# A change to a kernel

A Trainium2 kernel in raw Bass. Each change is traced through the code before it is run; then its result is given, and at the end why.

## The inputs

From the reference program:

~~~python
D_MODEL = 1024
BATCH = 1
SEQ = 256
DEPTH = 2
N_HEADS = 8
HEAD_DIM = D_MODEL // N_HEADS
ROT_DIM = HEAD_DIM // 4
ROPE_THETA = 500000.0
D_FF = ((8 * D_MODEL // 3 + 255) // 256) * 256
MOBA_BLOCK = 256
MOBA_TOPK = 3
MOBA_Q_CHUNK = 64
SB_Q_BLOCK = 128
N_A_LAYERS = DEPTH // 2
N_B_LAYERS = DEPTH - N_A_LAYERS
DEEPNORM_ALPHA = (2.0 * DEPTH) ** 0.25
DEEPNORM_BETA = (8.0 * DEPTH) ** -0.25
LN_EPS = 1e-5
N_SUB = 3
NEG_INF = -1e30
kernel_name = 'yoco_moba_stickbreak_macaron_deepnorm_adaln'
_drawn_inputs = setup_inputs
def setup_inputs(seed: int = 0) -> dict:
    key = jax.random.key(seed)
    ks = jax.random.split(key, 14)
    d, f = D_MODEL, D_FF
    nrm = jax.random.normal
    return {
        'x': nrm(ks[0], (BATCH, SEQ, d), jnp.float32),
        'c': nrm(ks[1], (BATCH, d), jnp.float32),
        'w_ada': nrm(ks[2], (DEPTH, d, 3 * N_SUB * d), jnp.float32) * (0.1 * d ** -0.5),
        'b_ada': nrm(ks[3], (DEPTH, 3 * N_SUB * d), jnp.float32) * 0.01,
        'ln_g': 1.0 + 0.02 * nrm(ks[4], (DEPTH, N_SUB, d), jnp.float32),
        'ln_b': 0.02 * nrm(ks[5], (DEPTH, N_SUB, d), jnp.float32),
        'w_ffn_in': nrm(ks[6], (DEPTH, 2, d, 2 * f), jnp.float32) * d ** -0.5,
        'w_ffn_out': nrm(ks[7], (DEPTH, 2, f, d), jnp.float32) * (f ** -0.5 * DEEPNORM_BETA),
        'w_qkv_a': nrm(ks[8], (N_A_LAYERS, d, 3 * d), jnp.float32) * d ** -0.5,
        'w_q_b': nrm(ks[9], (N_B_LAYERS, d, d), jnp.float32) * d ** -0.5,
        'w_kv_ada': nrm(ks[10], (d, 2 * d), jnp.float32) * (0.1 * d ** -0.5),
        'b_kv_ada': nrm(ks[11], (2 * d,), jnp.float32) * 0.01,
        'w_kv_b': nrm(ks[12], (d, 2 * d), jnp.float32) * d ** -0.5,
        'w_o': nrm(ks[13], (DEPTH, d, d), jnp.float32) * (d ** -0.5 * DEEPNORM_BETA),
    }
def setup_inputs(seed=0):
    import zlib
    import numpy as np
    out = dict(_drawn_inputs(seed))
    spreads = {}
    factors = {'b_ada': 8.0, 'b_kv_ada': 8.0}
    for name, (base, spread) in spreads.items():
        noise = np.random.default_rng([zlib.crc32(name.encode()), seed]).standard_normal(out[name].shape)
        drawn = base * np.exp(spread * noise) if base else spread * noise
        out[name] = __import__('jax').numpy.asarray(drawn.astype(out[name].dtype))
    for name, factor in factors.items():
        out[name] = (out[name] * factor).astype(out[name].dtype)
    return out
~~~

## The kernel

This version passes the check below. Parts that the changes do not touch are left out, as marked.

~~~python
from contextlib import ExitStack
import numpy as np
import concourse.bass as bass
from concourse import mybir
F32 = mybir.dt.float32
F32R = mybir.dt.float32r
BF16 = mybir.dt.bfloat16
ACT = mybir.ActivationFunctionType
ALU = mybir.AluOpType
AX = mybir.AxisListType
P = 128
D = 1024
SEQ = 256
KT = D // P
TT = SEQ // P
HEADS = 8
DH = D // HEADS
ROT = DH // 4
DFF = 2816
STEPS = DFF // 256
# ... lines 21 to 24 left out
CH = 2048
RAW = 5
STAGED = 8
SPL = 5
MODS = 9
# ... lines 30 to 42 left out
KV = 2
ORDER = [(0, 0), (0, 1), (0, 3), (0, 4), (0, 6), (0, 7), (0, 2), (0, 5),
         (KV, 0), (KV, 1), (1, 0), (1, 1), (0, 8),
         (1, 3), (1, 4), (1, 6), (1, 7), (1, 2), (1, 5), (1, 8)]
UNITS = len(ORDER)
BIAS_AT = [{0: 0, KV: MODS, 1: MODS + 2}[layer] + j for layer, j in ORDER]
def unit(layer, j):
    return ORDER.index((layer, j))
H_OF = [(unit(0, 0), unit(0, 1), None),
# ... lines 52 to 54 left out
        (unit(1, 0), unit(1, 1), None),
        (unit(1, 3), unit(1, 4), 3),
# ... lines 57 to 65 stand in the diff
C_ALL = 768
NORM_OF_FFN = [0, 2, 3, 5]
LAST_CHUNK = [N_FFN[0] + FFN_CHUNKS - 1, N_WO[0] + 3, N_FFN[1] + FFN_CHUNKS - 1,
              N_FFN[2] + FFN_CHUNKS - 1, N_WO[1] + 3, N_FFN[3] + FFN_CHUNKS - 1]
# ... lines 70 to 75 stand in the diff
PAIRS = IN_PAIR[0] + QKV_PAIRS + IN_PAIR[1] + KV_PAIRS + IN_PAIR[2] + Q_PAIRS + IN_PAIR[3]
PROJECTIONS = QKV_PAIRS + KV_PAIRS + Q_PAIRS
# ... lines 78 to 89 stand in the diff
    USE_ORDER += [list(range(N_QKV, N_FFN[1])), list(range(N_KV, N_FFN[2])), list(range(N_Q, N_FFN[3])), []][_f]
def used(n):
    return USE_ORDER.index(n) + 1
# ... lines 93 to 100 left out
def build(nc, x, c, w_ada, b_ada, ln_g, ln_b, w_ffn_in, w_ffn_out, w_qkv_a, w_q_b,
          w_kv_ada, b_kv_ada, w_kv_b, w_o, consts, out):
    ctx = ExitStack()
    with ctx:
        def sb(name, shape, dt=F32):
            return ctx.enter_context(nc.sbuf_tensor(name, shape, dt))
        def sem(name):
            return ctx.enter_context(nc.semaphore(name))
        raw = sb("raw", [P, RAW, CH])
        w_hi = sb("w_hi", [P, SPL, CH], F32R)
        w_lo = sb("w_lo", [P, SPL, CH], F32R)
        ada = sb("ada", [P, 2, 1024])
        acc = sb("acc", [P, 1024])
        x_sb = sb("x_sb", [P, TT, D])
# ... lines 115 to 119 left out
        tmp = sb("tmp", [P, 1536])
# ... lines 121 to 124 left out
        qT = sb("qT", [P, HEADS, SEQ])
        kT = sb("kT", [P, HEADS, SEQ])
        v_sb = sb("v_sb", [P, TT, D])
        cst = sb("cst", [P, C_ALL])
        modT = sb("modT", [P, UNITS, KT])
        coef = sb("coef", [P, len(H_OF), 2, KT])
        rowsT = sb("rowsT", [P, 256])
        cond = sb("cond", [P, 8])
        total = sb("total", [P, 2 * TT])
        nmean = sb("nmean", [P, TT])
        sq = sb("sq", [P, TT])
# ... lines 136 to 141 stand in the diff
        mx = sb("mx", [P, HEADS, 2])
        nmx = sb("nmx", [P, HEADS, 2])
        rs = sb("rs", [P, HEADS, 2])
# ... lines 145 to 151 stand in the diff
        strict = cst[:, C_STRICT:C_STRICT + P]
        keep = cst[:, C_KEEP:C_KEEP + P]
# ... lines 154 to 156 left out
        silu_t = [tmp[:, 1024:1280], tmp[:, 0:256]]
        a_full = [tmp[:, 1280:1536], tmp[:, 256:512]]
# ... lines 159 to 166 left out
        psum = ctx.enter_context(nc.psum_tensor("psum", [P, 8, 512], F32))
        gu = [psum[:, 0, :], psum[:, 1, :]]
        misc = [psum[:, 2, :], psum[:, 3, :]]
        misc2 = psum[:, 2:4, :].rearrange("p b n -> p (b n)")
        y = [psum[:, 4 + i, :] for i in range(4)]
        y_tok = [psum[:, 4 + 2 * t:6 + 2 * t, :].rearrange("p b n -> p (b n)") for t in range(TT)]
        raw_in = [sem(f"raw_in{i}") for i in range(RAW)]
        w_hi_ready = sem("w_hi_ready")
# ... lines 175 to 190 stand in the diff
        cond_ready = sem("cond_ready")
# ... lines 192 to 194 left out
        turned = sem("turned")
        h_act = sem("h_act")
        h_dve = sem("h_dve")
        h_hi_ready = sem("h_hi_ready")
        h_lo_ready = sem("h_lo_ready")
        coef_ready = sem("coef_ready")
        silu_ready = sem("silu_ready")
        a_ready = sem("a_ready")
        a_hi_ready = sem("a_hi_ready")
        a_lo_ready = sem("a_lo_ready")
        gate_ready = sem("gate_ready")
        first_tile = sem("first_tile")
        a_turned = sem("a_turned")
        tile_kept = sem("tile_kept")
# ... lines 209 to 240 left out
        def ada_view(w):
            return w.rearrange("(p k) n -> p k n", k=8)
        def inner_chunk(slot, w, start, half):
            to = slot.rearrange("p (k g n) -> p k g n", k=4, g=2)
            rows = rows_by_tile(w)[:, 4 * half:4 * half + 4, :]
            return [(to[:, :, g, :], rows[:, :, start + g * DFF:start + g * DFF + 256]) for g in range(2)]
        def columns_chunk(slot, w, start, half):
            to = slot.rearrange("p (k n) -> p k n", k=4)
            rows = rows_by_tile(w)[:, 4 * half:4 * half + 4, start:start + 512]
            return [(to[:, 2 * i:2 * i + 2, :], rows[:, 2 * i:2 * i + 2, :]) for i in range(2)]
        def rows_chunk(slot, w, start):
# ... lines 252 to 262 stand in the diff
            return w_hi[:, SPLIT[n][0], :]
# ... lines 264 to 266 left out
        def _(sp):
# ... lines 268 to 275 stand in the diff
                w_in, w_out = w_ffn_in[f // 2, f % 2], w_ffn_out[f // 2, f % 2]
# ... lines 277 to 283 stand in the diff
                    if f == 0 and s == 2:
                        sp.dma_start(cst[:, P:], consts[:, P:]).then_inc(cst_in, 16)
                o = out_chunk(f, STEPS - 1)
                load(o, rows_chunk(slot_of(o), w_out, DFF - 256))
            def load_pairs(pairs, w, starts):
                for n, start in zip(pairs, starts):
                    for half in range(2):
                        load(n + half, columns_chunk(slot_of(n + half), w, start, half))
            def load_wo(layer):
                for j in range(4):
# ... lines 294 to 311 stand in the diff
            load_ffn(1)
            load_pairs(KV_PAIRS, w_kv_b, (D, 0, 512, D + 512))
# ... lines 314 to 317 left out
            for t in range(TT):
                for half in range(2):
                    sp.wait_ge(x_ready, 2 * 5 + 2 * t + half + 1)
                    cols = slice(half * (D // 2), (half + 1) * (D // 2))
                    sp.dma_start(out[0, t * P:(t + 1) * P, cols], x_sb[:, t, cols]).then_inc(out_done, 16)
            sp.wait_ge(out_done, 64)
        @block.gpsimd
        def _(pool):
            def load_unit(u):
# ... lines 327 to 336 left out
                for row in range(8):
                    pool.wait_ge(acc_steps, 8 * u + row - 1)
                    pool.dma_start(ada[:, row % 2, :], ada_view(w)[:, row, j * D:(j + 1) * D])\
                        .then_inc(ada_in[row % 2], 16)
            for u in range(STAGED // 4, UNITS):
                load_unit(u)
        def inner_part(s, t, low):
# ... lines 344 to 354 stand in the diff
                bank, at = y[2 * (1 - t) + pair % 2], (k % 2 + 2 * (pair // 2)) * P
            else:
                bank, at = ((misc + y[0:2]) if t == 0 else (y[2:4] + misc))[pair], (k % 2) * P
# ... lines 358 to 364 left out
        def step_count(f, s, t):
            return 2 * STEPS * f + 2 * s + t + 1
        def wait_tile(engine, n, t):
# ... lines 368 to 374 stand in the diff
                act.wait_ge(raw_in[n % RAW], 32 * (n // RAW + 1))
                if SPLIT[n][1] is not None:
                    act.wait_ge(w_used, used(SPLIT[n][1]))
# ... lines 378 to 397 stand in the diff
                    split_hi(n + 3 * s + 3)
                    silu(f, s, 1)
# ... lines 400 to 413 left out
                if f < 3:
                    split_hi(n + 3 * s + 4)
                keep_gate(NORM_OF_FFN[f])
# ... lines 417 to 423 stand in the diff
                                                accum_out=modT[:, bass.ds(u, 1), k:k + 1].rearrange("p a k -> p (a k)"))
                last.then_inc(mod_ready, 1)
            def load_ln_rows(i):
                if i:
                    act.wait_ge(x_ready, 2 * i)
# ... lines 429 to 440 stand in the diff
                last.then_inc(h_act, 1)
            def h_hi(i, t, pair):
# ... lines 443 to 453 stand in the diff
                                     accum_out=sq[:, t:t + 1]).then_inc(sq_ready, 1)
# ... lines 455 to 474 left out
            def keep_tile(n, t):
                wait_tile(act, n, t)
                nc.scalar.activation(q_tok[t], gu[t], ACT.Copy).then_inc(tile_kept, 1)
            def keep_heads(n, t, side, group, scale=1.0):
                act.wait_ge(tile_turned, tile_count(TURNED, n, t))
# ... lines 480 to 486 left out
            for block_, row, b, first, rows in ((0, 0, b_ada[0], 0, 72), (0, 72, b_kv_ada, 0, 8),
                                                (1, 0, b_kv_ada, 8, 8), (1, 8, b_ada[1], 0, 72)):
                act.dma_start(tmp[row:row + rows, (2 + block_) * P:(3 + block_) * P],
                              b.rearrange("(k p) -> k p", p=P)[first:first + rows, :]).then_inc(rows_in, 16)
            act.wait_ge(c_in, 16)
# ... lines 492 to 502 stand in the diff
            q0, k0, q1, k1, v0, v1 = QKV_PAIRS
# ... lines 504 to 511 left out
            def keep_probT(h):
                act.wait_ge(probT_ready, h + 1)
                nc.scalar.activation(qT[:, h, :], y[2 + h % 2][:, 0:SEQ], ACT.Copy)
                nc.scalar.activation(kT[:, h, 0:P], y[2 + h % 2][:, SEQ:384], ACT.Copy).then_inc(probT_kept, 1)
# ... lines 516 to 660 left out
        def _(dve):
            steps = [0]
            def own(instruction):
                steps[0] += 1
                instruction.then_inc(dve_step, 1)
                dve.wait_ge(dve_step, steps[0])
            def split_lo(n):
# ... lines 668 to 701 stand in the diff
                a, b = coef[:, i, 0, :], coef[:, i, 1, :]
                both = modT[:, shift:scale + 1, :]
                own(nc.vector.tensor_tensor(both, both, biasT[:, BIAS_AT[shift]:BIAS_AT[scale] + 1, :], ALU.add))
                if norm_i is None:
                    nc.vector.tensor_copy(b, modT[:, shift, :])
                    nc.vector.tensor_scalar_add(a, modT[:, scale, :], 1.0).then_inc(coef_ready, 1)
                    return
                g_t = lnT[:, 0, norm_i * KT:(norm_i + 1) * KT]
                b_t = lnT[:, 1, norm_i * KT:(norm_i + 1) * KT]
                own(nc.vector.scalar_tensor_tensor(out=b, in0=modT[:, scale, :], scalar=1.0, in1=b_t,
                                                   op0=ALU.add, op1=ALU.mult))
                own(nc.vector.tensor_tensor(b, b, modT[:, shift, :], ALU.add))
                nc.vector.scalar_tensor_tensor(out=a, in0=modT[:, scale, :], scalar=1.0, in1=g_t,
# ... lines 715 to 724 stand in the diff
                def quarter(s, t):
                    at = 2 * s + t - 1
# ... lines 727 to 743 stand in the diff
                        x_shifted(norm_before, s - 2)
                    quarter(s, 0)
# ... lines 746 to 761 left out
                inner(f, s, 1)
                if f < 3:
# ... lines 764 to 786 stand in the diff
                else:
                    dve.wait_ge(y_ready, 3 * i + 2 * t + half + 1)
                cols = slice(half * (D // 2), (half + 1) * (D // 2))
# ... lines 790 to 793 left out
            def mean(t):
                nc.vector.tensor_scalar(nmean[:, t:t + 1], total[:, 2 * t:2 * t + 1], total[:, 2 * t + 1:2 * t + 2],
                                        -1.0 / D, ALU.add, ALU.mult).then_inc(mean_ready, 1)
# ... lines 797 to 803 left out
            def x_scaled(i, t):
                dve.wait_ge(ln_row_in, 32 * (i + 1))
                dve.wait_ge(xn_ready, 4 * i + 2 * t + 2)
                nc.vector.tensor_tensor(x_sb[:, t, :], z[:, t, :], g_row[:, :], ALU.mult).then_inc(x_scaled_done, 1)
# ... lines 808 to 823 left out
            def last_norm(i):
# ... lines 825 to 827 left out
                def scaled(t):
# ... lines 829 to 831 left out
                    for half in range(2):
                        cols = slice(half * (D // 2), (half + 1) * (D // 2))
                        nc.vector.scalar_tensor_tensor(out=x_sb[:, t, cols], in0=x_sb[:, t, cols],
                                                       scalar=rstd[:, t:t + 1], in1=b_row[:, cols],
                                                       op0=ALU.mult, op1=ALU.add).then_inc(x_ready, 1)
# ... lines 837 to 850 left out
            def keep_yT(layer, h):
# ... lines 852 to 878 stand in the diff
            q0, k0, q1, k1, v0, v1 = QKV_PAIRS
            def rope(pair, t):
                dve.wait_ge(tile_kept, tile_count(PROJECTIONS, pair, t))
# ... lines 882 to 884 left out
                wide = [P, 4, ROT]
# ... lines 886 to 1027 left out
        def _(pe):
            def three(dst, stat, mov, start, stop):
                (s_hi, s_lo), (m_hi, m_lo) = stat, mov
                nc.tensor.matmul(dst, s_hi, m_hi, start=start, stop=False)
# ... lines 1032 to 1038 stand in the diff
                return hi_of(n)[:, at:at + 512], lo_of(n)[:, at:at + 512]
            def h_tok(k, t):
                return hT_hi[:, k, t * P:(t + 1) * P], hT_lo[:, k, t * P:(t + 1) * P]
            def turn_normed(i, t):
                for half in range(2):
                    pe.wait_ge(xn_ready, 4 * i + 2 * t + half + 1)
                    for k in range(4 * half, 4 * half + 4):
                        last = nc.tensor.transpose(turn_place(H_AFTER_NORM[i], t, k), z[:, t, k * P:(k + 1) * P], ident)
                    last.then_inc(turned, 1)
            def turn_x(i, t):
# ... lines 1049 to 1059 stand in the diff
                for half in range(2):
                    last = nc.tensor.matmul(misc[half], neg_ones[:, :], acc[:, half * 512:(half + 1) * 512],
                                            start=True, stop=True)
                last.then_inc(unit_out, 1)
            def stay_busy(times):
                for _ in range(times):
                    nc.tensor.matmul(gu[0], zeros[:, 0:P], zeros[:, :], start=True, stop=True)
            def wide(n, t, h=None, between=(None, None)):
                at_k, other = between
                for k in range(KT):
                    if k == at_k:
                        other()
                    if k % 4 == 0:
# ... lines 1073 to 1084 stand in the diff
                        hi, lo = operand(j, t)
                        m, dst = w_rows(n, j, half), y[2 * t + half]
                        nc.tensor.matmul(dst, hi, m[0], start=first and j == 0, stop=False)
                        nc.tensor.matmul(dst, hi, m[1], start=False, stop=False)
                        end = nc.tensor.matmul(dst, lo, m[0], start=False, stop=last and j == 1)
                return end
            def last_rows(chunks, operands, ready, i, between=None):
                for half in range(2):
                    for c in (1, 2):
                        if half == 0:
                            pe.wait_ge(w_lo_ready, chunks[c] + 1)
# ... lines 1096 to 1106 left out
                for c in range(3):
                    add_rows(chunks[c], operands[c], 1, (1,), last=c == 2).then_inc(w_used, 1)
            def lead(n, i):
                wide(n, 0, H_AFTER_NORM[i], between=(6, lambda: turn_normed(i, 1)))
# ... lines 1111 to 1117 stand in the diff
            def inner_done(f, s, t):
# ... lines 1119 to 1133 stand in the diff
                    if first_unit is not None and s % 2 == 1 and 1 < s < STEPS - 1:
                        pe.wait_ge(mod_ready, kept(first_unit + (s - 1) // 2 - 1))
# ... lines 1136 to 1143 left out
                    pe.wait_ge(w_lo_ready, o + 1)
# ... lines 1145 to 1184 left out
            def output_rows(layer, j, tiles=(0, 1)):
                pe.wait_ge(yT_lo_ready, HEADS * layer + 2 * j + 2)
                pe.wait_ge(w_lo_ready, N_WO[layer] + j + 1)
                for t in tiles:
                    end = add_rows(N_WO[layer] + j, heads_pair(j), t, first=j == 0)
                if t == 1:
                    end.then_inc(w_used, 1)
# ... lines 1192 to 1195 left out
            pe.wait_ge(cst_in, 16)
            pe.wait_ge(rows_in, 96)
            for r in range(2):
                last = nc.tensor.transpose(misc[1][:, 48 * r:48 * r + 48], tmp[0:48, r * P:(r + 1) * P],
                                           ident[0:48, 0:48])
            for block_ in range(2):
                last = nc.tensor.transpose(misc[1][:, 96 + 80 * block_:176 + 80 * block_],
# ... lines 1203 to 1219 stand in the diff
                if h >= 2:
                    pe.wait_ge(exp_done, h - 1)
# ... lines 1222 to 1226 left out
            def turn_probs(h):
# ... lines 1228 to 1233 left out
                last.then_inc(probT_ready, 1)
# ... lines 1235 to 1350 left out
    row, col = np.arange(P)[:, None], np.arange(P)[None, :]
# ... lines 1352 to 1357 left out
    half = ROT // 2
# ... lines 1359 to 1361 left out
        for at in (ROT * t, ROT * t + half):
# ... lines 1363 to 1381 left out
~~~

## The check

Each version is built for the chip and then run in the instruction-level simulator with its race detector on. The run must end, and the outputs must be finite and agree with the reference within bounds. A version can fail by a data race, a semaphore race, a deadlock, NaN or inf, wrong values, a read of memory that it has not written, or a refusal by the build. The simulator fills memory that was never written with NaN and refuses most reads of bytes that still belong to an earlier tile.

## Change 1, to the kernel above

~~~diff
--- before.py
+++ after.py
@@ -57,9 +57,9 @@
         (unit(1, 6), unit(1, 7), 4)]
 GATE_OF = [unit(0, 2), unit(0, 5), unit(0, 8), unit(1, 2), unit(1, 5), unit(1, 8)]
 def kept(u):
-    return sum(v not in GATE_OF for v in range(u + 1))
+    return sum(v not in GATE_OF for v in range(2, u + 1))
 FIRST_UNIT = [unit(0, 3), unit(KV, 0), unit(1, 3), None]
-START_PRODUCTS = (24, 24)
+START_PRODUCTS = (12, 10, 12, 10)
 GATE_W = [0.5, 1.0, 0.5, 0.5, 1.0, 0.5]
 C_ID, C_TRI, C_CAUSAL, C_STRICT, C_KEEP, C_COS, C_SIN = (
     0, 128, 256, 384, 512, 640, 704)
@@ -70,6 +70,7 @@
 H_OF_FFN = [0, 2, 4, 6]
 H_AFTER_NORM = [1, 2, 3, 5, 6]
 IN_PAIR = [[N_FFN[f] + (3 * s - 1 if s else 0) for s in range(STEPS)] for f in range(4)]
+IN_PAIR[0][1] = 1
 QKV_PAIRS = [N_QKV + 2 * i for i in range(6)]
 KV_PAIRS = [N_KV + 2 * i for i in range(4)]
 Q_PAIRS = [N_Q + 2 * i for i in range(2)]
@@ -78,12 +79,17 @@
 TURNED = QKV_PAIRS[:4] + KV_PAIRS[1:3] + Q_PAIRS
 def tile_count(pairs, n, t):
     return 2 * pairs.index(n) + t + 1
+def half_of(n, half):
+    return n + (2 if n < 2 else 1) * half
 def out_chunk(f, s):
     return N_FFN[f] + (3 * s + 4 if s < STEPS - 1 else FFN_CHUNKS - 1)
 USE_ORDER = []
 for _f in range(4):
     for _s in range(STEPS):
-        USE_ORDER += [IN_PAIR[_f][_s], IN_PAIR[_f][_s] + 1]
+        if _f == 0 and _s < 2:
+            USE_ORDER += [2 * _s, 2 * _s + 1]
+        else:
+            USE_ORDER += [IN_PAIR[_f][_s], IN_PAIR[_f][_s] + 1]
         if 1 <= _s <= STEPS - 3:
             USE_ORDER.append(out_chunk(_f, _s - 1))
     USE_ORDER += [out_chunk(_f, STEPS - 3 + i) for i in range(3)]
@@ -136,6 +142,7 @@
         sd = sb("sd", [P, TT])
         rstd = sb("rstd", [P, TT])
         neg_ones = sb("neg_ones", [P, P])
+        one = sb("one", [P, 1])
         zeros = sb("zeros", [P, 512], BF16)
         masks = sb("masks", [P, 3, P], BF16)
         eps_t = sb("eps_t", [P, 1])
@@ -145,7 +152,7 @@
         rinv = sb("rinv", [P, HEADS, 2])
         lnT = rowsT[:, 0:96].rearrange("p (r n) -> p r n", r=2)
         biasT = rowsT[:, 96:256].rearrange("p (u k) -> p u k", k=KT)
-        acc0 = tmp[:, 512:1536]
+        acc0 = tmp[:, 1024:1536]
         ident = cst[:, C_ID:C_ID + P]
         tri = cst[:, C_TRI:C_TRI + P]
         causal = cst[:, C_CAUSAL:C_CAUSAL + P]
@@ -175,16 +182,17 @@
         w_lo_ready = sem("w_lo_ready")
         w_used = sem("w_used")
         ada_in = [sem(f"ada_in{i}") for i in range(2)]
-        staged_in = [sem(f"staged_in{i}") for i in range(STAGED + 1)]
+        staged_in = [sem(f"staged_in{i}") for i in range(STAGED + 2)]
+        staged_used = sem("staged_used")
+        start_sums = sem("start_sums")
         bias_in = sem("bias_in")
         gate_cleared = sem("gate_cleared")
         acc_steps = sem("acc_steps")
         unit_out = sem("unit_out")
         mod_ready = sem("mod_ready")
-        second_half_kept = sem("second_half_kept")
         masks_ready = sem("masks_ready")
         cst_in = sem("cst_in")
-        x_in = sem("x_in")
+        x_in = [sem(f"x_in{t}") for t in range(TT)]
         c_in = sem("c_in")
         rows_in = sem("rows_in")
         set_up = sem("set_up")
@@ -252,11 +260,8 @@
             to = slot.rearrange("p (j n) -> p j n", j=2)
             return [(to[:, j:j + 1, :], rows_by_tile(w[start + j * P:start + (j + 1) * P, :])) for j in range(2)]
         def staged(m):
-            if m < 3:
-                return (qT, kT, v_sb)[m][:, :, :].rearrange("p a n -> p (a n)").rearrange("p (k n) -> p k n", k=2)
-            if m < 7:
-                return raw[:, m - 2, :].rearrange("p (k n) -> p k n", k=2)
-            return ada[:, :, :]
+            place = (qT, kT, v_sb)[m % 4][:, :, :].rearrange("p a n -> p (a n)") if m % 4 < 3 else raw[:, 4, :]
+            return place.rearrange("p (r n) -> p r n", r=4)
         def slot_of(n):
             return raw[:, n % RAW, :]
         def hi_of(n):
@@ -268,8 +273,8 @@
             def load(n, parts):
                 if n >= RAW:
                     sp.wait_ge(w_lo_ready, n - RAW + 1)
-                elif n >= 1:
-                    sp.wait_ge(acc_steps, 2 * (n + 2) + 2)
+                elif n == 4:
+                    sp.wait_ge(acc_steps, 16)
                 for dst, src in parts:
                     sp.dma_start(dst, src).then_inc(raw_in[n % RAW], 16)
             def load_ffn(f):
@@ -277,7 +282,8 @@
                 for s in range(STEPS):
                     n = IN_PAIR[f][s]
                     for half in range(2):
-                        load(n + half, inner_chunk(slot_of(n + half), w_in, 256 * s, half))
+                        if n > 1:
+                            load(n + half, inner_chunk(slot_of(n + half), w_in, 256 * s, half))
                     if s:
                         o = out_chunk(f, s - 1)
                         load(o, rows_chunk(slot_of(o), w_out, 256 * (s - 1)))
@@ -294,18 +300,37 @@
                     n = N_WO[layer] + j
                     load(n, rows_chunk(slot_of(n), w_o[layer], 256 * j))
             sp.dma_start(cond[:, :], c.rearrange("a (p k) -> p (a k)", k=8)).then_inc(c_in, 16)
-            for m in range(STAGED):
-                dst = staged(m)
-                src = ada_view(w_ada[0])[:, 2 * (m % 4):2 * (m % 4) + 2, D * (m // 4):D * (m // 4 + 1)]
-                if m < STAGED - 1:
-                    sp.dma_start(dst, src).then_inc(staged_in[m], 16)
+            def load_staged(m):
+                unit_, rows, cols = m // 2 % 2, 4 * (m % 2), m // 4
+                src = ada_view(w_ada[0])[:, rows:rows + 4, D * unit_ + 512 * cols:D * unit_ + 512 * cols + 512]
+                if m == 7:
+                    sp.wait_ge(acc_steps, 4)
+                elif m >= 4:
+                    sp.wait_ge(staged_used, m - 3)
+                if m % 4 < 3:
+                    sp.dma_start(staged(m), src).then_inc(staged_in[m], 16)
                 else:
-                    sp.dma_start(dst[:, 0, :], src[:, 0, :]).then_inc(staged_in[m], 16)
-                    sp.dma_start(dst[:, 1, :], src[:, 1, :]).then_inc(staged_in[m + 1], 16)
-                if m == 3:
-                    sp.dma_start(cst[:, 0:P], consts[:, 0:P]).then_inc(cst_in, 16)
-            for t in range(TT):
-                sp.dma_start(x_sb[:, t, :], x[0, t * P:(t + 1) * P, :]).then_inc(x_in, 16)
+                    sp.dma_start(staged(m)[:, 0:2, :], src[:, 0:2, :]).then_inc(staged_in[m], 16)
+                    sp.dma_start(staged(m)[:, 2:4, :], src[:, 2:4, :]).then_inc(staged_in[8 + m // 4], 16)
+            def load_first(n):
+                load(n, inner_chunk(slot_of(n), w_ffn_in[0, 0], 256 * (n % 2), n // 2))
+            def load_x(t):
+                sp.dma_start(x_sb[:, t, :], x[0, t * P:(t + 1) * P, :]).then_inc(x_in[t], 16)
+            load_staged(0)
+            load_staged(1)
+            sp.dma_start(cst[:, 0:P], consts[:, 0:P]).then_inc(cst_in, 16)
+            load_x(0)
+            load_first(0)
+            load_staged(2)
+            load_x(1)
+            load_staged(3)
+            load_first(1)
+            load_staged(4)
+            load_staged(5)
+            load_staged(6)
+            load_first(2)
+            load_staged(7)
+            load_first(3)
             load_ffn(0)
             load_pairs(QKV_PAIRS, w_qkv_a[0], (0, D, 512, D + 512, 2 * D, 2 * D + 512))
             load_wo(0)
@@ -344,11 +369,19 @@
             if (s, t) == (STEPS - 1, 1):
                 return a_end[:, low, :, :]
             return (a_lo if low else a_hi)[:, s % 2, :, t * P:(t + 1) * P]
-        def inner_bank(s, t):
-            bank = misc[t] if s < STEPS - 1 else gu[t]
+        def step_bank(f, s, t):
+            return misc[t] if (f, s) == (0, 1) else gu[t]
+        def inner_bank(f, s, t):
+            bank = gu[t] if s == STEPS - 1 or (f, s) == (0, 0) else misc[t]
             return bank[:, 0:256].rearrange("p (j n) -> p j n", j=2)
+        def turned_count(i, t, half):
+            return 4 * i + 2 * (1 - t if i == 4 else t) + half + 1
         def modulated(i, t, half):
-            return 4 * i + 2 * (1 - t if i == 4 else t) + half + 1
+            return 2 * half + t + 1 if i == 0 else turned_count(i, t, half)
+        def split_count(i, t, pair):
+            return 4 * (pair // 2) + 2 * t + pair % 2 + 1 if i == 0 else 8 * i + 4 * t + pair + 1
+        def coef_count(i, half):
+            return half + 1 if i == 0 else i + 2
         def turn_place(i, t, k):
             pair = k // 2
             if i in (0, 4):
@@ -368,7 +401,7 @@
             if t == 0:
                 engine.wait_ge(first_tile, PAIRS.index(n) + 1)
             else:
-                engine.wait_ge(w_used, used(n + 1))
+                engine.wait_ge(w_used, used(half_of(n, 1)))
         @block.scalar
         def _(act):
             def split_hi(n):
@@ -378,20 +411,34 @@
                 nc.scalar.activation(hi_of(n), slot_of(n), ACT.Copy).then_inc(w_hi_ready, 1)
             def silu(f, s, t):
                 wait_tile(act, IN_PAIR[f][s], t)
-                nc.scalar.activation(silu_t[t], gu[t][:, 0:256], ACT.Silu).then_inc(silu_ready, 1)
+                if (f, s) == (0, 1):
+                    act.wait_ge(a_ready, step_count(0, 0, t))
+                nc.scalar.activation(silu_t[t], step_bank(f, s, t)[:, 0:256], ACT.Silu).then_inc(silu_ready, 1)
             def inner_hi(f, s, t):
                 act.wait_ge(a_turned, step_count(f, s, t))
-                nc.scalar.activation(inner_part(s, t, 0), inner_bank(s, t), ACT.Copy).then_inc(a_hi_ready, 1)
+                nc.scalar.activation(inner_part(s, t, 0), inner_bank(f, s, t), ACT.Copy).then_inc(a_hi_ready, 1)
             def ffn(f):
                 first_unit, n = FIRST_UNIT[f], N_FFN[f]
-                if f in (0, 2):
-                    split_hi(n + 2)
-                silu(f, 0, 0)
-                split_hi(n + 3)
-                silu(f, 0, 1)
-                inner_hi(f, 0, 0)
-                split_hi(n + 4)
-                for s in range(1, STEPS - 1):
+                if f == 0:
+                    silu(f, 0, 0)
+                    silu(f, 0, 1)
+                    split_hi(n + 4)
+                    silu(f, 1, 0)
+                    inner_hi(f, 0, 0)
+                    silu(f, 1, 1)
+                    inner_hi(f, 0, 1)
+                    inner_hi(f, 1, 0)
+                    for c in range(5, 8):
+                        split_hi(n + c)
+                else:
+                    if f == 2:
+                        split_hi(n + 2)
+                    silu(f, 0, 0)
+                    split_hi(n + 3)
+                    silu(f, 0, 1)
+                    inner_hi(f, 0, 0)
+                    split_hi(n + 4)
+                for s in range(2 if f == 0 else 1, STEPS - 1):
                     split_hi(n + 3 * s + 2)
                     silu(f, s, 0)
                     inner_hi(f, s - 1, 1)
@@ -417,7 +464,7 @@
                 inner_hi(f, s, 1)
                 nc.scalar.preload_act_table(ACT.Sqrt)
             def keep_unit(u, tiles=KT):
-                act.wait_ge(unit_out, u + 1)
+                act.wait_ge(unit_out, u - 1)
                 for k in range(tiles):
                     src = misc[k // 4][:, (k % 4) * P:(k % 4 + 1) * P]
                     last = nc.scalar.activation(src, src, ACT.Copy,
@@ -429,12 +476,12 @@
                 act.dma_start(g_row[:, :], ln_g[i // 3, i % 3, :].partition_broadcast(P)).then_inc(ln_row_in, 16)
                 act.dma_start(b_row[:, :], ln_b[i // 3, i % 3, :].partition_broadcast(P)).then_inc(ln_row_in, 16)
             def keep_gate(i):
-                act.wait_ge(unit_out, GATE_OF[i] + 1)
+                act.wait_ge(unit_out, GATE_OF[i] - 1)
                 nc.scalar.activation(gate[:, :], misc2, ACT.Copy, scale=-GATE_W[i], bias=GATE_W[i])\
                   .then_inc(gate_ready, 1)
             def h_pair(i, t, half):
-                act.wait_ge(turned, modulated(i, t, half))
-                act.wait_ge(coef_ready, i + 1)
+                act.wait_ge(turned, turned_count(i, t, half))
+                act.wait_ge(coef_ready, coef_count(i, half))
                 for k in (4 * half, 4 * half + 1):
                     last = nc.scalar.activation(h_fulls[t][:, k, :], turn_place(i, t, k),
                                                 ACT.Identity, scale=coef[:, i, 0, k:k + 1], bias=coef[:, i, 1, k:k + 1])
@@ -443,11 +490,13 @@
                 act.wait_ge(h_dve if pair % 2 else h_act, modulated(i, t, pair // 2))
                 nc.scalar.activation(hT_hi[:, 2 * pair:2 * pair + 2, t * P:(t + 1) * P],
                                      h_fulls[t][:, 2 * pair:2 * pair + 2, :], ACT.Copy).then_inc(h_hi_ready, 1)
+            def h_half(i, t, half):
+                h_pair(i, t, half)
+                h_hi(i, t, 2 * half)
+                h_hi(i, t, 2 * half + 1)
             def h_tile(i, t):
                 for half in range(2):
-                    h_pair(i, t, half)
-                    h_hi(i, t, 2 * half)
-                    h_hi(i, t, 2 * half + 1)
+                    h_half(i, t, half)
             def deviation(i, t):
                 act.wait_ge(mean_ready, 2 * i + t + 1)
                 nc.scalar.activation(y_tok[t], z[:, t, :], ACT.Square, bias=nmean[:, t:t + 1],
@@ -492,11 +541,14 @@
             nc.scalar.activation(cond[:, :], cond[:, :], ACT.Silu).then_inc(cond_ready, 1)
             act.wait_ge(rows_turned, 1)
             nc.scalar.activation(rowsT[:, :], misc[1][:, 0:256], ACT.Copy).then_inc(rows_ready, 1)
-            keep_unit(0, KT // 2)
-            keep_unit(1, KT // 2)
-            for t in range(TT):
-                h_tile(0, t)
-                split_hi(t)
+            split_hi(0)
+            for half in range(2):
+                for t in range(TT):
+                    h_half(0, t, half)
+                if half == 0:
+                    split_hi(1)
+                    split_hi(2)
+            split_hi(3)
             ffn(0)
             norm(0, ACT.Exp, N_QKV + 2)
             n = N_QKV
@@ -668,34 +720,46 @@
                 dve.wait_ge(w_hi_ready, n + 1)
                 nc.vector.tensor_tensor(lo_of(n), slot_of(n), hi_of(n).bitcast(F32), ALU.subtract)\
                   .then_inc(w_lo_ready, 1)
+            def start_rows(m, sums, first):
+                dve.wait_ge(staged_in[m], 16)
+                for r in range(4):
+                    if m % 4 == 3 and r == 2:
+                        dve.wait_ge(staged_in[8 + m // 4], 16)
+                    row = 4 * (m % 2) + r
+                    factor, src = cond[:, row:row + 1], staged(m)[:, r, :]
+                    if first and r == 0:
+                        nc.vector.tensor_scalar(sums, src, factor, None, ALU.mult).then_inc(acc_steps, 1)
+                        continue
+                    dve.wait_ge(acc_steps, {3: 0, 5: 4, 6: 8, 7: 12}[m] + r)
+                    nc.vector.scalar_tensor_tensor(out=sums, in0=src, scalar=factor, in1=sums,
+                                                   op0=ALU.mult, op1=ALU.add).then_inc(acc_steps, 1)
             def accumulate(u, q):
-                sums = acc[:, :]
-                if u < STAGED // 4:
-                    src = staged(4 * u + q)
-                    dve.wait_ge(staged_in[4 * u + q], 16)
-                    if u == 0:
-                        sums = acc0
-                else:
-                    src = ada
-                    if q == 0:
-                        dve.wait_ge(unit_out, u)
+                if q == 0:
+                    if u == 2:
+                        dve.wait_ge(start_sums, 2)
+                    else:
+                        dve.wait_ge(unit_out, u - 2)
                 for r in range(2):
-                    if u >= STAGED // 4:
-                        dve.wait_ge(ada_in[r], 64 * (u - STAGED // 4) + 16 * q + 16)
-                    if 4 * u + q == STAGED - 1 and r == 1:
-                        dve.wait_ge(staged_in[STAGED], 16)
+                    dve.wait_ge(ada_in[r], 64 * (u - 2) + 16 * q + 16)
                     factor = cond[:, 2 * q + r:2 * q + r + 1]
                     if q == 0 and r == 0:
                         if u not in GATE_OF:
-                            nc.vector.tensor_scalar(sums, src[:, r, :], factor, None, ALU.mult).then_inc(acc_steps, 1)
+                            nc.vector.tensor_scalar(acc[:, :], ada[:, r, :], factor, None, ALU.mult)\
+                              .then_inc(acc_steps, 1)
                             continue
                         dve.wait_ge(bias_in, 16 * GATE_OF.index(u) + 16)
                         base = gate[:, :]
                     else:
                         dve.wait_ge(acc_steps, 8 * u + 2 * q + r)
-                        base = sums
-                    nc.vector.scalar_tensor_tensor(out=sums, in0=src[:, r, :], scalar=factor, in1=base,
+                        base = acc[:, :]
+                    nc.vector.scalar_tensor_tensor(out=acc[:, :], in0=ada[:, r, :], scalar=factor, in1=base,
                                                    op0=ALU.mult, op1=ALU.add).then_inc(acc_steps, 1)
+            def start_coefficients(half):
+                dve.wait_ge(start_sums, half + 1)
+                cols, sums = slice(4 * half, 4 * half + 4), misc[0] if half == 0 else y[2]
+                nc.vector.tensor_tensor(coef[:, 0, 1, cols], sums[:, 0:4], biasT[:, BIAS_AT[0], cols], ALU.add)
+                nc.vector.tensor_tensor(coef[:, 0, 0, cols], sums[:, 8:12], coef[:, 0, 0, cols], ALU.add)\
+                  .then_inc(coef_ready, 1)
             def coefficients(i):
                 shift, scale, norm_i = H_OF[i]
                 dve.wait_ge(mod_ready, kept(scale))
@@ -715,10 +779,12 @@
                                                op0=ALU.add, op1=ALU.mult).then_inc(coef_ready, 1)
             def inner(f, s, t):
                 dve.wait_ge(silu_ready, step_count(f, s, t))
-                nc.vector.tensor_tensor(a_full[t], gu[t][:, 256:512], silu_t[t], ALU.mult).then_inc(a_ready, 1)
+                if (f, s) == (0, 1):
+                    dve.wait_ge(a_turned, step_count(0, 0, t))
+                nc.vector.tensor_tensor(a_full[t], step_bank(f, s, t)[:, 256:512], silu_t[t], ALU.mult).then_inc(a_ready, 1)
             def inner_lo(f, s, t):
                 dve.wait_ge(a_hi_ready, step_count(f, s, t))
-                nc.vector.tensor_tensor(inner_part(s, t, 1), inner_bank(s, t), inner_part(s, t, 0).bitcast(F32),
+                nc.vector.tensor_tensor(inner_part(s, t, 1), inner_bank(f, s, t), inner_part(s, t, 0).bitcast(F32),
                                         ALU.subtract).then_inc(a_lo_ready, 1)
             def ffn(f, operands, norm_before=None):
                 n, i, first_unit = N_FFN[f], NORM_OF_FFN[f], FIRST_UNIT[f]
@@ -727,17 +793,33 @@
                     u = GATE_OF[i] if at >= 16 else None if first_unit is None else first_unit + at // 4
                     if u is not None and 0 <= at < 20:
                         accumulate(u, at % 4)
-                split_lo(n + 2)
-                inner(f, 0, 0)
-                split_lo(n + 3)
-                inner(f, 0, 1)
-                inner_lo(f, 0, 0)
-                if norm_before is not None:
-                    x_scaled(norm_before, 0)
-                    x_scaled(norm_before, 1)
-                quarter(0, 1)
-                split_lo(n + 4)
-                for s in range(1, STEPS - 1):
+                if f == 0:
+                    inner(f, 0, 0)
+                    inner(f, 0, 1)
+                    split_lo(n + 4)
+                    inner(f, 1, 0)
+                    inner_lo(f, 0, 0)
+                    quarter(0, 1)
+                    inner(f, 1, 1)
+                    inner_lo(f, 0, 1)
+                    inner_lo(f, 1, 0)
+                    split_lo(n + 5)
+                    quarter(1, 0)
+                    split_lo(n + 6)
+                    quarter(1, 1)
+                    split_lo(n + 7)
+                else:
+                    split_lo(n + 2)
+                    inner(f, 0, 0)
+                    split_lo(n + 3)
+                    inner(f, 0, 1)
+                    inner_lo(f, 0, 0)
+                    if norm_before is not None:
+                        x_scaled(norm_before, 0)
+                        x_scaled(norm_before, 1)
+                    quarter(0, 1)
+                    split_lo(n + 4)
+                for s in range(2 if f == 0 else 1, STEPS - 1):
                     split_lo(n + 3 * s + 2)
                     inner(f, s, 0)
                     if s in (2, 3) and norm_before is not None:
@@ -764,23 +846,25 @@
                     split_lo(n + 3 * s + 4)
                 inner_lo(f, s, 1)
             def h_pair(i, t, half):
-                dve.wait_ge(turned, modulated(i, t, half))
-                dve.wait_ge(coef_ready, i + 1)
+                dve.wait_ge(turned, turned_count(i, t, half))
+                dve.wait_ge(coef_ready, coef_count(i, half))
                 for k in (4 * half + 2, 4 * half + 3):
                     last = nc.vector.tensor_scalar(h_fulls[t][:, k, :], turn_place(i, t, k),
                                                    coef[:, i, 0, k:k + 1], coef[:, i, 1, k:k + 1], ALU.mult, ALU.add)
                 last.then_inc(h_dve, 1)
             def h_lo(i, t, pair):
-                dve.wait_ge(h_hi_ready, 8 * i + 4 * t + pair + 1)
+                dve.wait_ge(h_hi_ready, split_count(i, t, pair))
                 at = hT_hi[:, 2 * pair:2 * pair + 2, t * P:(t + 1) * P]
                 nc.vector.tensor_tensor(hT_lo[:, 2 * pair:2 * pair + 2, t * P:(t + 1) * P],
                                         h_fulls[t][:, 2 * pair:2 * pair + 2, :], at.bitcast(F32),
                                         ALU.subtract).then_inc(h_lo_ready, 1)
+            def h_half(i, t, half):
+                h_pair(i, t, half)
+                h_lo(i, t, 2 * half)
+                h_lo(i, t, 2 * half + 1)
             def h_tile(i, t):
                 for half in range(2):
-                    h_pair(i, t, half)
-                    h_lo(i, t, 2 * half)
-                    h_lo(i, t, 2 * half + 1)
+                    h_half(i, t, half)
             def residual(i, t, half):
                 if (t, half) == (1, 1):
                     dve.wait_ge(w_used, used(LAST_CHUNK[i]))
@@ -852,27 +936,27 @@
                 dve.wait_ge(yT_hi_ready, HEADS * layer + h + 1)
                 nc.vector.tensor_tensor(yT_part(h, 1), value_bank(layer, h), yT_part(h, 0).bitcast(F32),
                                         ALU.subtract).then_inc(yT_lo_ready, 1)
-            def keep_second_half(u):
-                dve.wait_ge(unit_out, u + 1)
-                nc.vector.reduce_sum(modT[:, u, KT // 2:KT], misc[1].rearrange("p (k n) -> p k n", n=P), AX.X)\
-                  .then_inc(second_half_kept, 1)
             nc.vector.memset(eps_t[:, :], EPS)
             nc.vector.memset(neg_ones[:, :], -1.0)
+            nc.vector.memset(one[:, :], 1.0)
             nc.vector.memset(zeros[:, :], 0.0).then_inc(set_up, 1)
             dve.wait_ge(cond_ready, 1)
-            for u in range(2):
-                for q in range(4):
-                    accumulate(u, q)
-                    if u == 1 and q == 0:
-                        keep_second_half(0)
-            keep_second_half(1)
             dve.wait_ge(rows_ready, 1)
-            dve.wait_ge(second_half_kept, 2)
-            coefficients(0)
-            h_tile(0, 0)
+            own(nc.vector.tensor_scalar_add(coef[:, 0, 0, :], biasT[:, BIAS_AT[1], :], 1.0))
             split_lo(0)
-            h_tile(0, 1)
+            start_rows(3, acc[:, 0:512], True)
+            start_coefficients(0)
+            for t in range(TT):
+                h_half(0, t, 0)
             split_lo(1)
+            start_rows(5, acc0, True)
+            start_rows(6, acc[:, 512:1024], True)
+            start_rows(7, acc[:, 512:1024], False)
+            split_lo(2)
+            start_coefficients(1)
+            for t in range(TT):
+                h_half(0, t, 1)
+            split_lo(3)
             ffn(0, (1,))
             norm(0)
             n = N_QKV
@@ -1032,7 +1116,7 @@
                 nc.tensor.matmul(dst, s_hi, m_lo, start=False, stop=False)
                 return nc.tensor.matmul(dst, s_lo, m_hi, start=False, stop=stop)
             def w_half(n, k):
-                m, at = n + k // 4, (k % 4) * 512
+                m, at = half_of(n, k // 4), (k % 4) * 512
                 return hi_of(m)[:, at:at + 512], lo_of(m)[:, at:at + 512]
             def w_rows(n, j, half):
                 at = j * 1024 + half * 512
@@ -1049,11 +1133,11 @@
                 for k in range(KT):
                     last = nc.tensor.transpose(turn_place(i, t, k), x_sb[:, t, k * P:(k + 1) * P], ident)
                 last.then_inc(turned, 2)
-            def turn_unit(u, sums=acc):
+            def turn_unit(u):
                 pe.wait_ge(acc_steps, 8 * u + 8)
                 for k in range(KT):
                     last = nc.tensor.transpose(misc[k // 4][:, (k % 4) * P:(k % 4 + 1) * P],
-                                               sums[:, k * P:(k + 1) * P], ident)
+                                               acc[:, k * P:(k + 1) * P], ident)
                 last.then_inc(unit_out, 1)
             def spread_gate(i):
                 pe.wait_ge(acc_steps, 8 * GATE_OF[i] + 8)
@@ -1073,12 +1157,41 @@
                         pe.wait_ge(w_lo_ready, n + k // 4 + 1)
                     if k % 2 == 0:
                         if h is not None:
-                            pe.wait_ge(h_lo_ready, 8 * h + 4 * t + k // 2 + 1)
+                            pe.wait_ge(h_lo_ready, split_count(h, t, k // 2))
                     last = three(gu[t], h_tok(k, t), w_half(n, k), k == 0, k == KT - 1)
                     if t == 1 and k % 4 == 3:
                         last.then_inc(w_used, 1)
                 if t == 0:
                     last.then_inc(first_tile, 1)
+            def half_tile(s, t, half):
+                n = IN_PAIR[0][s]
+                pe.wait_ge(w_lo_ready, half_of(n, half) + 1)
+                for k in range(4 * half, 4 * half + 4):
+                    if k % 2 == 0:
+                        pe.wait_ge(h_lo_ready, split_count(0, t, k // 2))
+                    last = three(step_bank(0, s, t), h_tok(k, t), w_half(n, k), k == 0, k == KT - 1)
+                if t == 1:
+                    last.then_inc(w_used, 1)
+                elif half == 1:
+                    last.then_inc(first_tile, 1)
+            def sum_staged(m, dst, first):
+                pe.wait_ge(staged_in[m], 16)
+                for r in range(4):
+                    row = 4 * (m % 2) + r
+                    for k in range(4):
+                        last = nc.tensor.matmul(dst[:, k:k + 1], staged(m)[:, r, k * P:(k + 1) * P],
+                                                cond[:, row:row + 1], start=first and r == 0 and k == 0, stop=True,
+                                                skip_group_check=True)
+                last.then_inc(staged_used, 1)
+            def sum_start(sums, dst):
+                for k in range(4):
+                    last = nc.tensor.matmul(dst[:, k:k + 1], sums[:, k * P:(k + 1) * P], one[:, :],
+                                            start=False, stop=True, skip_group_check=True)
+                return last
+            def add_nothing(times):
+                for _ in range(times):
+                    nc.tensor.matmul(misc[1], zeros[:, 0:P], zeros[:, :], start=False, stop=False,
+                                     skip_group_check=True)
             def add_rows(n, operand, t, halves=(0, 1), first=False, last=False):
                 for half in halves:
                     for j in range(2):
@@ -1111,7 +1224,7 @@
             def turn_inner(f, s, t):
                 pe.wait_ge(a_ready, step_count(f, s, t))
                 for j in range(2):
-                    last = nc.tensor.transpose(inner_bank(s, t)[:, j, :], a_full[t][:, j * P:(j + 1) * P], ident)
+                    last = nc.tensor.transpose(inner_bank(f, s, t)[:, j, :], a_full[t][:, j * P:(j + 1) * P], ident)
                 last.then_inc(a_turned, 1)
             def inner(s):
                 return lambda j, t: (inner_part(s, t, 0)[:, j, :], inner_part(s, t, 1)[:, j, :])
@@ -1119,15 +1232,30 @@
                 pe.wait_ge(a_lo_ready, step_count(f, s, t))
             def ffn(f, norm_before=None):
                 first_unit, h, pairs = FIRST_UNIT[f], H_OF_FFN[f], IN_PAIR[f]
-                if norm_before is None:
-                    wide(pairs[0], 0, h)
+                if f == 0:
+                    for t in range(TT):
+                        half_tile(0, t, 1)
+                    half_tile(1, 0, 1)
+                    turn_inner(f, 0, 0)
+                    half_tile(1, 1, 1)
+                    turn_inner(f, 0, 1)
+                    turn_inner(f, 1, 0)
+                    o = out_chunk(f, 0)
+                    pe.wait_ge(w_lo_ready, o + 1)
+                    inner_done(f, 0, 0)
+                    add_rows(o, inner(0), 0, first=True)
+                    inner_done(f, 0, 1)
+                    add_rows(o, inner(0), 1, first=True).then_inc(w_used, 1)
                 else:
-                    lead(pairs[0], norm_before)
-                if f == 2:
-                    pe.wait_ge(tile_kept, tile_count(PROJECTIONS, KV_PAIRS[3], 1))
-                wide(pairs[0], 1, h)
-                turn_inner(f, 0, 0)
-                for s in range(1, STEPS):
+                    if norm_before is None:
+                        wide(pairs[0], 0, h)
+                    else:
+                        lead(pairs[0], norm_before)
+                    if f == 2:
+                        pe.wait_ge(tile_kept, tile_count(PROJECTIONS, KV_PAIRS[3], 1))
+                    wide(pairs[0], 1, h)
+                    turn_inner(f, 0, 0)
+                for s in range(2 if f == 0 else 1, STEPS):
                     last = s == STEPS - 1
                     pe.wait_ge(a_ready, step_count(f, s - 1, 0))
                     wide(pairs[s], 0)
@@ -1203,17 +1331,31 @@
                                            tmp[0:80, (2 + block_) * P:(3 + block_) * P], ident[0:80, 0:80])
             last.then_inc(rows_turned, 1)
             pe.wait_ge(rows_ready, 1)
-            turn_unit(0, acc0)
+            pe.wait_ge(cond_ready, 1)
+            sum_staged(0, misc[0][:, 0:4], True)
+            sum_staged(1, misc[0][:, 0:4], False)
+            pe.wait_ge(x_in[0], 16)
+            turn_x(0, 0)
             stay_busy(START_PRODUCTS[0])
-            pe.wait_ge(mod_ready, 1)
-            pe.wait_ge(second_half_kept, 1)
-            turn_unit(1)
-            pe.wait_ge(x_in, 16 * TT)
-            turn_x(0, 0)
+            sum_staged(2, misc[0][:, 8:12], False)
+            pe.wait_ge(x_in[1], 16)
             turn_x(0, 1)
             stay_busy(START_PRODUCTS[1])
-            pe.wait_ge(mod_ready, 2)
-            pe.wait_ge(second_half_kept, 2)
+            pe.wait_ge(acc_steps, 4)
+            sum_start(acc, misc[0][:, 8:12]).then_inc(start_sums, 1)
+            stay_busy(START_PRODUCTS[3])
+            for t in range(TT):
+                half_tile(0, t, 0)
+            sum_staged(4, y[2][:, 0:4], True)
+            pe.wait_ge(coef_ready, 1)
+            for t in range(TT):
+                half_tile(1, t, 0)
+            pe.wait_ge(acc_steps, 8)
+            sum_start(acc0, y[2][:, 0:4])
+            add_nothing(START_PRODUCTS[2])
+            pe.wait_ge(acc_steps, 16)
+            sum_start(acc[:, 512:1024], y[2][:, 8:12]).then_inc(start_sums, 1)
+            add_nothing(START_PRODUCTS[3])
             ffn(0)
             def scores(h):
                 pe.wait_ge(head_kept, 4 * (h // 4) + 4)
~~~

### Trace

1. The hunks, in order.
- Constants: `kept` counts from unit 2, and `START_PRODUCTS` has four entries.
- Chunk tables: `IN_PAIR[0][1] = 1`, new `half_of`, and `USE_ORDER` for the first two steps.
- Buffers: new `one` [P,1]; `acc0` shrinks to `tmp[:, 1024:1536]`.
- Semaphores: `staged_in` has 10, `x_in` becomes a list, `staged_used` and `start_sums` are new, `second_half_kept` goes.
- SP: `staged(m)` reuses qT, kT, v_sb and raw slot 4; new load order.
- Helpers: `step_bank`, `inner_bank`, `turned_count`, `modulated`, `split_count`, `coef_count`.
- ACT: `ffn(0)` prelude, `unit_out` thresholds, half-wise h.
- DVE: `start_rows`, `start_coefficients`, `ffn(0)` prelude.
- PE: `half_tile`, `sum_staged`, `sum_start`, `add_nothing`, new start sequence.

2. Chunk contents. `load_first(n)` passes start `256 * (n % 2)` and half `n // 2`. Chunks 0 and 2 are step 0's halves, and 1 and 3 are step 1's. `half_of(0,1)=2` and `half_of(1,1)=3` agree. `load_ffn(0)` skips n=0 and n=1, then loads chunk 4, then 5 and 6. `USE_ORDER` still begins 0,1,2,3,4. PE increments `w_used` after half_tile(0,1,0), (1,1,0), (0,1,1), (1,1,1), then the rows of chunk 4, so counts 1 to 5 match. The `SPLIT` table is left out, but this prefix of `USE_ORDER` is what it was before.

3. Which modulation sums are formed? m//2%2 gives the unit, m%2 the row half, m//4 the column half.
- First columns: m=0,1 go to `misc[0][:, 0:4]`; m=2 and DVE's m=3 sum go to 8:12.
- Second columns: m=4 and DVE's m=5 go to `y[2][:, 0:4]`; m=6 and 7 are summed in `acc[:, 512:1024]` and go to 8:12.
- Multiplying `staged[:, r, kP:(k+1)P]` transposed by a cond column puts feature kP+m on partition m, which is the layout of `coef`. DVE's sums meet `one` the same way. Both operands are F32 in SBUF and the output is PSUM, as TensorE needs.

4. Written bits. `start=first and r == 0 and k == 0` clears the whole bank once, as the Trainium skill's PSUM page says of `first_mm`: bits go, data stays. Columns 1 to 3 and 8 to 11 then find clear bits, overwrite first and add afterwards. In misc[0] nothing else is written between sum_staged(0) and the first `sum_start`; turn_x(0,0) and turn_x(0,1) use y[2],y[3] and y[0],y[1], and `stay_busy` uses gu[0]. Correct sums result.

5. Does sum_staged(4) spoil the turned x in y[2]? Tile 0's pair 0 lies in columns 0:256 and pair 2 in 256:512. PE has already passed both half_tile(0,t,0), whose wait is `h_lo_ready` ≥ 2 then 4, so pair 0 is consumed. Pair 2's data survives the bit clear. ACT's next read of y[2] waits for `coef_ready` 2, which follows `start_sums` 2. Bank collision and overwrite both close there.

6. Is misc[0] overwritten before DVE reads the sums? half_tile(1,0,0) stands behind `pe.wait_ge(coef_ready, 1)`, incremented by the second DVE read. `add_nothing` adds zero to misc[1] with start=False after half_tile(1,1,0) has set all 512 columns' bits; the partial product is unchanged. Rows read from misc[1] finished before `rows_ready`. No `stay_busy` on gu[0] follows half_tile(0,0,0).

7. `acc_steps` by hand. start_rows(3): values 1 to 4, waits 1,2,3. start_rows(5): 5 to 8, waits 5,6,7. start_rows(6): 9 to 12, waits 9,10,11. start_rows(7, first False): waits 12,13,14,15, ends at 16. That equals 8*2, the base for accumulate(2). PE's waits 4, 8, 16 cover acc, acc0 and the upper acc.

8. Staging reuse. m=4,5,6 wait `staged_used` 1,2,3, raised by sum_staged(0),(1),(2) over qT,kT,v_sb. m=7 waits `acc_steps` 4, when DVE has finished raw slot 4. Chunk 4 waits 16, when m=7 has been read, including the part under staged_in[9]. Each `staged_in` receives one DMA of 16. Pool's first ada load waits 15 and ada is no longer a staging place.

9. Start deadlock? SP blocks first at m=4, needing sum_staged(0), which needs staged 0, cst, rows and cond, all issued earlier or on ACT. At m=6 sum_staged(2) needs x_in[0], already issued. At m=7 DVE needs split_lo(0), hence chunk 0, and staged 3, both issued. ACT's split_hi(2) needs chunk 2, behind m=6 only. DVE's start_rows(7) and split_lo(2) precede start_coefficients(1), and PE's `start_sums` 2 needs nothing later. It closes.

10. Counts of h for i=0. turn_x adds 2 per tile; `turned_count` is 1,2 and 3,4. ACT and DVE run half 0 tile 0, half 0 tile 1, half 1 tile 0, half 1 tile 1, so `modulated` is 1,2,3,4. `split_count` is 1,2 / 3,4 / 5,6 / 7,8. For i≥1 the formulas are the old ones. `coef_ready` has two increments for i=0, so `i + 2` holds for i=1.

11. ffn(0) prelude. Step 0 uses gu, step 1 misc.
- PE order: half_tile(0,0,1), (0,1,1), (1,0,1), turn(0,0), half_tile(1,1,1), turn(0,1), turn(1,0), chunk 4 rows.
- ACT: silu(1,0) waits first_tile 2 and a_ready 1; inner_hi(0,0) waits a_turned 1; silu(1,1) waits w_used 4 and a_ready 2.
- DVE: inner(1,0) waits silu_ready 3 and a_turned 1; inner_lo(0,0) waits a_hi 1; inner(1,1) waits silu_ready 4 and a_turned 2.

No wait points forward: turn(0,0) needs only a_ready 1, and turn(1,0) needs a_ready 3. The order of every counter stays 2s+t+1. silu_t and a_full are guarded by the two added waits.

12. Banks at this point. Chunk 4's rows overwrite y[0..3]; half_tile(0,t,1) waited h_lo 6 and 8, so all turned x is used. wide for step 2 overwrites gu[t]; PE has passed `inner_done(f, 0, t)` for both. silu_t[0] covers acc0, but first_tile 1 follows sum_start(acc0) on PE. ACT inner_hi(0,0) reads gu[0] while DVE inner(1,0) reads misc[0]: different banks.

13. Entry into the loop at s=2. Splits 5,6,7 are done on both engines; s=2 begins with 8. quarter(0,1), (1,0), (1,1) are at = 0,1,2, and s=2 continues at 3. accumulate(2,0) waits `start_sums` 2 before overwriting acc. Unit 2's turn makes unit_out 1 = u-1, and kept(2)=1 meets its mod_ready. The turn(1,1) and later rows are in left-out loop lines; the prelude replaces what s=1 used to do up to the same state.

14. Removed names. `one` is set before `set_up` and before acc_steps, so sum_start sees it. `x_in` and `second_half_kept` have no printed leftover use. The place of `h_fulls` is left out; an overlap with qT, kT, v_sb or acc would now matter, since staged 4 to 7 live beside h. No printed line shows one.

15. Weighing. The riskiest access is sum_staged(4) and sum_start into y[2] beside unread turned x; the h_lo_ready waits in half_tile and `coef_ready` 2 close it. No fault is found in the printed lines. The forecast is a pass, with residual doubt over the unseen aliases.

Verdict before the run: it passes the check (chance of passing: 84 in 100).

### Result

The version passed the check. It also gave the right result on a Trainium2 chip.

## Why change 1 passed

A near version failed with a semaphore race:

~~~text
SemaphoreRace: PE (I-4347) waits for semaphore $129 x_in >= 16, which can be met by SP (I-56) (incremented it to 16) and also by SP (I-60) (incremented it to 32): on hardware the wait may pass after either.
~~~

From that version to this one:

~~~diff
--- before.py
+++ after.py
@@ -193,5 +193,5 @@
         masks_ready = sem("masks_ready")
         cst_in = sem("cst_in")
-        x_in = sem("x_in")
+        x_in = [sem(f"x_in{t}") for t in range(TT)]
         c_in = sem("c_in")
         rows_in = sem("rows_in")
@@ -316,5 +316,5 @@
                 load(n, inner_chunk(slot_of(n), w_ffn_in[0, 0], 256 * (n % 2), n // 2))
             def load_x(t):
-                sp.dma_start(x_sb[:, t, :], x[0, t * P:(t + 1) * P, :]).then_inc(x_in, 16)
+                sp.dma_start(x_sb[:, t, :], x[0, t * P:(t + 1) * P, :]).then_inc(x_in[t], 16)
             load_staged(0)
             load_staged(1)
@@ -412,4 +412,6 @@
             def silu(f, s, t):
                 wait_tile(act, IN_PAIR[f][s], t)
+                if (f, s) == (0, 1):
+                    act.wait_ge(a_ready, step_count(0, 0, t))
                 nc.scalar.activation(silu_t[t], step_bank(f, s, t)[:, 0:256], ACT.Silu).then_inc(silu_ready, 1)
             def inner_hi(f, s, t):
@@ -778,4 +780,6 @@
             def inner(f, s, t):
                 dve.wait_ge(silu_ready, step_count(f, s, t))
+                if (f, s) == (0, 1):
+                    dve.wait_ge(a_turned, step_count(0, 0, t))
                 nc.vector.tensor_tensor(a_full[t], step_bank(f, s, t)[:, 256:512], silu_t[t], ALU.mult).then_inc(a_ready, 1)
             def inner_lo(f, s, t):
@@ -1331,9 +1335,9 @@
             sum_staged(0, misc[0][:, 0:4], True)
             sum_staged(1, misc[0][:, 0:4], False)
-            pe.wait_ge(x_in, 16)
+            pe.wait_ge(x_in[0], 16)
             turn_x(0, 0)
             stay_busy(START_PRODUCTS[0])
             sum_staged(2, misc[0][:, 8:12], False)
-            pe.wait_ge(x_in, 16 * TT)
+            pe.wait_ge(x_in[1], 16)
             turn_x(0, 1)
             stay_busy(START_PRODUCTS[1])
~~~

The easiest place to break is PE's start, which now turns tile 0 while tile 1's load may still be in flight. `load_x(0)` and `load_x(1)` are issued on SP with nothing in between that waits for the first to land.

In the near version both loads incremented the single `x_in`, and PE waited `pe.wait_ge(x_in, 16)` before `turn_x(0, 0)`. The message names that wait (I-4347). SP I-56 takes the value to 16 and I-60 takes it to 32, so either can satisfy it.

The Trainium skill's DMA page gives the chip's side. A DMA's completion is up to 16 separate increments. With two DMAs in flight on one semaphore, the later one's increments can fill the count before the earlier has landed. PE could then transpose rows of `x_sb[:, 0, :]` that had not arrived. Harm from the near version on the chip is likely, not run.

This version has `x_in = [sem(f"x_in{t}") for t in range(TT)]`, `.then_inc(x_in[t], 16)` and waits on `x_in[0]` and `x_in[1]`, so each count has one source. The same diff also adds two waits for step 1, on `a_ready` in `silu` and on `a_turned` in `inner`, which keep `silu_t` and `a_full` until step 0's readers are done; the message does not concern them. The kernel before the change used one `x_in` safely because its only wait was for `16 * TT`, the total of both loads, which needs all 32 increments.

The trace in hindsight. The forecast was right, but no step weighed the two loads against one semaphore. Step 1 records "`x_in` becomes a list", and steps 9 and 14 only check that `x_in[0]` is issued and that no old use remains.

Step 12 is false in "silu_t[0] covers acc0": `silu_t[0]` is `tmp[:, 1024:1280]`, 256 of acc0's 512 columns, and `a_full[0]` takes `1280:1536`. The ordering it cites still holds, since `a_full[0]` is written after `silu_ready`.

Recounted and correct: `acc_steps` 4, 8, 16, `h_lo_ready` 6 and 8, and Pool's 15.

Step 2 rested on the unprinted `SPLIT`, step 13 on left-out loop lines, step 14 on the place of `h_fulls`. The passing runs settle those doubts for this version.

To carry over. When a change lets a consumer start after the first of several DMAs in flight instead of after all of them, check that each partial wait has a semaphore that only its own DMA increments, or that every increment it does not count is ordered after the wait or after the increments it counts; a shared one is also safe for the full total.
